# A change to a kernel

A Trainium2 kernel in raw Bass. Each change is traced through the code before it is run; then its result is given, and at the end why.

## The inputs

From the reference program:

~~~python
D_MODEL = 1024
BATCH = 1
SEQ = 512
DEPTH = 2
N_MEM = 256
EPS = 1e-6
HEAD_DIM = 128
RET_HEADS = D_MODEL // (2 * HEAD_DIM)
RET_DK = HEAD_DIM
RET_DV = HEAD_DIM
RET_CHUNK = 128
ROPE_BASE = 10000.0
HG_HEADS = D_MODEL // (2 * HEAD_DIM)
HG_DK = HEAD_DIM
HG_DV = HEAD_DIM
HG_CHUNK = 64
F_FLOOR = 1e-6
DSA_HEADS = D_MODEL // HEAD_DIM
DSA_HD = HEAD_DIM
DSA_BRANCHES = ((128, 1), (512, 4), (2048, 16))
DSA_BLOCK = 128
REL_BUCKETS = 32
REL_MAX_DIST = 2048
XA_HEADS = 4
XA_HD = D_MODEL // XA_HEADS
D_FF = ((8 * D_MODEL // 3 + 127) // 128) * 128
CONV_W = 3
N_EVEN = (DEPTH + 1) // 2
N_ODD = DEPTH // 2
EV_SIZES = (RET_HEADS * RET_DK, RET_HEADS * RET_DK, RET_HEADS * RET_DV, RET_HEADS * RET_DV,
            HG_HEADS * HG_DK, HG_HEADS * HG_DK, HG_HEADS * HG_DV, HG_HEADS * HG_DV)
EV_IN = sum(EV_SIZES)
EV_OUT = RET_HEADS * RET_DV + HG_HEADS * HG_DV
OD_IN = 3 * DSA_HEADS * DSA_HD
OD_OUT = DSA_HEADS * DSA_HD
HEAD_DIM_2 = 64
D_ATTN = D_MODEL // 2
def setup_inputs(seed=0):
    out = dict(first_inputs(seed))
    for name, value in second_inputs(seed + 1).items():
        if name != "x":
            out[name + "_2"] = value
    return out
def setup_inputs(seed=0):
    import zlib
    import numpy as np
    out = dict(_drawn_inputs(seed))
    spreads = {}
    factors = {'ev_ret_norm_g': 3.48,
     'ev_hg_norm_g': 3.3,
     'od_q_norm_g': 8.0,
     'od_k_norm_g': 8.0,
     'xa_norm_g': 8.0,
     'xa_mem_norm_g': 6.813,
     'xa_q_norm_g': 8.0,
     'xa_k_norm_g': 8.0,
     'ffn_conv_b': 4.454,
     'q_norm_g_2': 21.444,
     'k_norm_g_2': 8.0,
     'norm_ffn_g_2': 3.242,
     'pool_scale_2': 3.101}
    for name, (base, spread) in spreads.items():
        noise = np.random.default_rng([zlib.crc32(name.encode()), seed]).standard_normal(out[name].shape)
        drawn = base * np.exp(spread * noise) if base else spread * noise
        out[name] = jnp.asarray(drawn.astype(out[name].dtype))
    for name, factor in factors.items():
        out[name] = (out[name] * factor).astype(out[name].dtype)
    return out
~~~

## The kernel

This version passes the check below. Parts that the changes do not touch are left out, as marked.

~~~python
import contextlib
import math
import numpy as np
import concourse.bass as bass
from concourse import mybir
F32 = mybir.dt.float32
F32R = mybir.dt.float32r
I32 = mybir.dt.int32
ALU = mybir.AluOpType
ACT = mybir.ActivationFunctionType
AX = mybir.AxisListType
P = 128
S = 512
M = 256
D = 1024
KT = D // P
ST = S // P
FT = 22
EPS = 1e-6
F_FLOOR = 1e-6
MASKED = -1e30
UNIT = 2048
# ... lines 23 to 30 left out
PX_N = sum(n for _, n in PX.values())
P2 = {}
for _name, _n in (("mix", KT), ("q", 1), ("k", 1), ("cw", 6), ("ps", KT), ("ffn", KT)):
    P2[_name] = (sum(n for _, n in P2.values()), _n)
P2_N = sum(n for _, n in P2.values())
# ... lines 36 to 42 stand in the diff
PV_LAG = 5
HG_BLOCK = 4
def fox_row(r):
    return 2 * (r // 8) + r % 2, r % 8 // 2
E_W = 640
FW = 7 * 8 + P
CHAIN_2, CHAIN_P = 118, 12
def tables():
    t = np.arange(S, dtype=np.float32)
    half = P // 2
# ... lines 53 to 88 left out
        self.base, self.off = 0, 0
# ... lines 90 to 100 left out
        self.eng, self.sem = eng, chain_sem
        self.job = Pos()
        self.unit = Pos()
        self.piece = Pos()
        self.ar = Pos()
        self.sq = Pos()
        self.stat = Pos()
        self.bc = Pos()
        self.nrm = Pos()
        self.rw = Pos()
# ... lines 111 to 122 left out
    def link(self, ins):
        ins.then_inc(self.sem, 1)
        self.chain.off += 1
        self.eng.wait_ge(self.sem, self.chain.v)
    @contextlib.contextmanager
    def repeat(self, n, **per):
        before = {k: (pos.base, pos.off) for k, pos in self.all.items()}
# ... lines 130 to 134 left out
        for k, (base, off) in before.items():
# ... lines 136 to 139 left out
def program(nc, a, out, scratch):
    ctx = contextlib.ExitStack()
    with ctx:
        WS_T = 44
        base = (nc.sbuf_base + 31) // 32 * 32
        ws = ctx.enter_context(nc.sbuf_tensor("ws", [P, WS_T, S], F32))
        assert nc.sbuf_base - base == WS_T * S * 4
        wsr = nc.alloc_sbuf_tensor_at("wsr", [P, WS_T, S], F32R, offset=base)
        def sb(name, shape, dt=F32):
            return ctx.enter_context(nc.sbuf_tensor(name, shape, dt))
        def sem(name):
            return ctx.enter_context(nc.semaphore(name))
        x = sb("x", [P, KT, S])
        hH = sb("hH", [P, KT, S], F32R)
        hL = sb("hL", [P, KT, S], F32R)
        raw = sb("raw", [P, 2, UNIT])
        wH = sb("wH", [P, 2, UNIT], F32R)
        wL = sb("wL", [P, 2, UNIT], F32R)
        sq = sb("sq", [P, 2, 2, S])
        tn = sb("tn", [P, 2, S])
# ... lines 160 to 166 left out
        par1 = sb("par1", [P, 2, P1_N])
        parx = sb("parx", [P, PX_N])
        par2 = sb("par2", [P, 3, P2_N])
# ... lines 170 to 172 left out
        fb = sb("fb", [8, 3])
# ... lines 174 to 178 left out
        rsb = sb("rsb", [P, 32])
# ... lines 180 to 188 left out
        G = ctx.enter_context(nc.psum_tensor("G", [P, 4, S], F32))
        psS = ctx.enter_context(nc.psum_tensor("psS", [P, 2, S], F32))
        psT = ctx.enter_context(nc.psum_tensor("psT", [P, 2, S], F32))
        st = psS[:, 0, 0:64]
        QR, KR, V0, RG, SD, GQ, KEY, CUM, GI, GG, DEC, RST = 0, 4, 8, 12, 16, 19, 23, 27, 31, 35, 39, 43
        ROT = 16
        OS, XC, OS2 = QR, KR, KEY
        ZA, ZB, DD, SX2, SX1, RO = 0, 4, 8, 12, 16, 39
        MEMT, MH, ML, KX, MV, XQ, XP, XPT = 0, 4, 8, 12, 16, 20, 28, 32
        XOL, XOH = 0, 36
        OQ, OK, OV, OE, OP, OPT = 0, 8, 16, 24, 32, 36
        FQ, FK, FV, FP, CDEC, FNC, FPT, CX, CB, CC, PX_, PINV, PL = 0, 4, 8, 12, 42, 16, 24, 32, 34, 36, 38, 40, 42
        MG, GATE, MGH, MGL = 8, 16, 24, 32
# ... lines 202 to 209 left out
        at = 0
        for half in (8, 16, 32, 64, 128):
# ... lines 212 to 225 left out
        rb33 = ws[0:33, 31, 0:8]
        oh33 = ws[0:33, 19:23, :].rearrange("p a b -> p (a b)")[:, 0:3 * E_W].rearrange("p (b w) -> p b w", b=3)
        bb = ws[0:8, 23:27, :].rearrange("p a b -> p (a b)")[:, 0:3 * E_W].rearrange("p (b w) -> p b w", b=3)
        bm = ws[0:8, 27:29, :].rearrange("p a b -> p (a b)")[:, 0:E_W]
        bs = ws[0:8, 29:31, :].rearrange("p a b -> p (a b)")[:, 0:E_W]
        raw_in = [sem("raw_in0"), sem("raw_in1")]
        wh_ready, wl_ready = sem("wh_ready"), sem("wl_ready")
        job_done, job_free, piece_done = sem("job_done"), sem("job_free"), sem("piece_done")
        act_read = sem("act_read")
        sq_ready, sq_used = sem("sq_ready"), sem("sq_used")
        ms_ready, rs_ready = sem("ms_ready"), sem("rs_ready")
        diag_ready, rb_ready = sem("diag_ready"), sem("rb_ready")
        sum_ready, rh_ready, rl_ready = sem("sum_ready"), sem("rh_ready"), sem("rl_ready")
        taps_ready, prod_ready = sem("taps_ready"), sem("prod_ready")
        tn_ready, nh_ready, nl_ready = sem("tn_ready"), sem("nh_ready"), sem("nl_ready")
        s_done, mx_ready, p_exp, p_ready = sem("s_done"), sem("mx_ready"), sem("p_exp"), sem("p_ready")
        t_done, pt_ready = sem("t_done"), sem("pt_ready")
        x_in = [sem("x_in0"), sem("x_in1"), sem("x_in2"), sem("x_in3")]
        par_in, table_in = sem("par_in"), sem("table_in")
        mem_in, e_in, pinv_in = sem("mem_in"), sem("e_in"), sem("pinv_in")
        consts = sem("consts")
# ... lines 247 to 252 stand in the diff
        pv_done, pvh_ready, pv_free = sem("pv_done"), sem("pvh_ready"), sem("pv_free")
        c_out, c_in = sem("c_out"), [sem("c_in0"), sem("c_in1")]
# ... lines 255 to 259 left out
        b33_in, b33_mask = sem("b33_in"), sem("b33_mask")
        bias_sub, bias_exp, bias_sum, bias_ln, bias_row, bias_out = (
            sem("bias_sub"), sem("bias_exp"), sem("bias_sum"), sem("bias_ln"),
# ... lines 263 to 269 left out
        def col1(l, name, i, n=1):
            o = P1[name][0] + i
            return par1[:, l, o:o + n]
# ... lines 273 to 278 left out
        LAYER = dict(job=JOBS_2, unit=UNITS_2, sq=12, stat=6, bc=10, row=32, rw=16, sm=2, hd=FT // 2, piece=8,
                     lay=1, ar=14, mg=8, mh=4, pv=4)
# ... lines 281 to 293 stand in the diff
                    sp.dma_start(raw[:, j, :], a["units"][i * 2 + j]).then_inc(raw_in[j], 16)
            with sp.Fori(0, 2) as l:
                first = l * UNITS_2 + sum(UNITS_1)
                for n, of in enumerate(ORDER_2):
                    if n == 5:
                        sp.wait_ge(c_ready, l + 1)
                        sp.dma_start(scratch[:, 0:S], ws[0:8, CDEC, :]).then_inc(c_out, 16)
                        sp.wait_ge(c_out, l * 16 + 16)
                        for part, (h0, h1) in enumerate(((0, 2), (2, 8))):
                            sp.dma_start(ws[:, FNC + h0:FNC + h1, :],
                                         scratch[h0:h1, 0:S].unsqueeze(0).to_broadcast([P, h1 - h0, S]))\
                                .then_inc(c_in[part], 16)
                    sp.wait_ge(wl_ready, first + (n - 1))
                    sp.dma_start(raw[:, n % 2, :], a["units"][first + of]).then_inc(raw_in[n % 2], 16)
                with sp.Fori(len(ORDER_2) // 2, UNITS_2 // 2) as i:
                    for j in range(2):
                        sp.wait_ge(wl_ready, first + i * 2 + (j - 1))
                        sp.dma_start(raw[:, j, :], a["units"][first + i * 2 + j]).then_inc(raw_in[j], 16)
            for j in range(2):
                sp.wait_ge(wl_ready, N_UNITS + j - 1)
# ... lines 314 to 319 left out
        def _(pe):
            c = Counts(pe)
            def take_unit():
                pe.wait_ge(wl_ready, c.unit.v + 1)
            def take_job():
                pe.wait_ge(job_free, c.job.v + 1)
            def end_job(mm):
                mm.then_inc(job_done, 1)
                c.job.off += 1
# ... lines 329 to 335 left out
            def two_tiles(op, kts, ncol=256, a0=0, w=S, first=True, last=True, operand=None):
                for i, k in enumerate(kts):
                    if operand:
                        operand(k)
                    for t in range(2):
                        w0 = i * ncol + (a0 + t) * P
                        mm = passes(G[:, c.job.p * 2 + t, 0:w], w0, w0 + P, op, k, slice(0, w),
                                    first and i == 0, last and i == len(kts) - 1)
                return mm
            def plain(op, w=S, operand=None):
                take_unit()
                take_job()
                end_job(two_tiles(op, range(KT), w=w, operand=operand))
                c.unit.off += 1
# ... lines 350 to 385 left out
            def total():
                pe.wait_ge(sum_ready, c.sm.v + 1)
                wait(pe, ms_ready, c.stat.v)
                for tt in range(ST):
                    mm = pe.matmul(st[:, tt:tt + 1], sq[:, (c.sq.off + 3) % 2, 0, tt * P:tt * P + P], ones[:, 0:1],
                                   start=True, stop=True)
                mm.then_inc(sq_used, 1)
                c.sq.off += 4
                c.stat.off += 1
                c.sm.off += 1
            def spread(w=S, lo=0, hi=P, bank=None, o=None):
                pe.wait_ge(diag_ready, c.bc.v + 1)
                pe.matmul(psT[lo:hi, c.bc.p if bank is None else bank, 0:w] if o is None else o, ones[:, lo:hi],
                          diag[:, c.bc.p, 0:w], start=True, stop=True).then_inc(rb_ready, 1)
                c.bc.off += 1
            def residual(op, pieces=None, mem=False, operand=None):
                for jj in range(4):
                    if pieces is None:
                        plain(op, operand=operand if jj == 0 else None)
                    else:
                        take_job()
                        for n, kts in enumerate(pieces):
                            take_unit()
                            mm = two_tiles(op, kts, first=n == 0, last=n == len(pieces) - 1,
                                           operand=operand if jj == 0 else None)
# ... lines 411 to 416 left out
                    if mem and jj == 0:
                        for m in range(4):
# ... lines 419 to 433 stand in the diff
                pe.wait_ge(kv_ready, c.lay.v + 1)
                pe.wait_ge(ms_ready, c.stat.v)
# ... lines 436 to 457 left out
            h_op, m_op, a_op = (hH, hL), (mH, mL), (aH, aL)
# ... lines 459 to 463 left out
            def stored(jobs):
                def operand(k):
# ... lines 466 to 468 left out
            def ffn():
                first_jobs()
                with c.repeat(FT // 2 - 1, job=2, unit=2):
                    plain(h_op)
                    plain(h_op)
                def hidden(k):
                    if k % 2 == 0:
                        pe.wait_ge(ffn_ready, c.hd.v + (k // 2 + 2))
# ... lines 477 to 507 stand in the diff
                            h, jb = s_ // 4, s_ % 4
                            wait(pe, rp_ready, s_ - 1)
                            pe.matmul(psS[:, s_ % 2, 0:S - jb * P], ws[:, KR + h, jb * P:jb * P + P],
# ... lines 511 to 811 left out
        def _(act):
            c = Counts(act, act_chain)
            activation = nc.scalar.activation
            def split(done=job_done, count=None):
                g = c.unit
                act.wait_ge(raw_in[g.p], (g.base + (g.off - g.p)) * 8 + 16)
                if count is not None:
                    act.wait_ge(done, count)
                activation(wH[:, g.p, :], raw[:, g.p, :], ACT.Copy).then_inc(wh_ready, 1)
                g.off += 1
            def step(read=None, unit=True):
                act.wait_ge(job_done, c.job.v + 1)
                g = G[:, c.job.p * 2:c.job.p * 2 + 2, :]
                if read:
                    read(g)
                c.job.off += 1
                if unit:
                    split(job_done, c.job.v)
            def square(src, w=S):
                wait(act, sq_used, c.sq.v - 1)
                activation(sq[:, c.sq.p, :, 0:w], src, ACT.Square).then_inc(sq_ready, 1)
                c.sq.off += 1
            def store(dst, func):
                def read(g):
                    activation(dst, g, func).then_inc(act_read, 1)
                    c.ar.off += 1
                return read
            def heads(oH, w=S, src=None):
                for k in range(len(oH)):
                    act.wait_ge(tn_ready, c.nrm.v + 1)
                    activation(oH[k], src(k) if src else tn[:, k % 2, 0:w], ACT.Copy).then_inc(nh_ready, 1)
                    c.nrm.off += 1
# ... lines 844 to 897 left out
            def ffn(l, gain):
                def pair_step(i):
                    act.wait_ge(job_free, c.job.v + 3)
                    if l is not None:
                        for t in range(2):
                            ins = activation(sq[:, 0, t, :], tn[:, t, :], ACT.Identity,
                                             bias=par1[:, l, bass.ds(i * 2 + (P1["cb"][0] + t), 1)],
                                             scale=par1[:, l, bass.ds(i * 2 + (P1["cw"][0] + 2 * FT + t), 1)])
                        ins.then_inc(act_y, 1)
                    else:
                        activation(sq[:, 0], tn[:], ACT.Silu).then_inc(act_g, 1)
# ... lines 909 to 914 left out
                    activation(aH[:, bass.ds(i * 2, 2), :], sq[:, 1], ACT.Copy).then_inc(ffn_h, 1)
                    c.job.off += 1
                    c.hd.off += 1
                    split(job_done, c.job.v)
                with c.repeat(FT // 2, job=2, unit=2, hd=1) as i:
# ... lines 920 to 934 stand in the diff
                activation(bb, bb, ACT.Exp).then_inc(bias_exp, 1)
                act.wait_ge(lb_sub, 1)
                activation(lbt[:, 0:12], lbt[:, 0:12], ACT.Exp).then_inc(lb_exp, 1)
                act.wait_ge(bias_sum, 1)
                activation(bs, bs, ACT.Ln).then_inc(bias_ln, 1)
# ... lines 940 to 957 stand in the diff
                    act.wait_ge(ln_in, 1)
                    activation(flat(CUM, 4), flat(CUM, 4), ACT.Ln).then_inc(ln_ready, 1)
# ... lines 960 to 965 left out
                    activation(ws[:, RST, :], flat(CUM, 4).rearrange("p (n l) -> p n l", l=4)[:, :, 3], ACT.Exp)\
                        .then_inc(t4_ready, 1)
                    act.wait_ge(tn_ready, c.nrm.v + 4)
                    for h in range(4):
# ... lines 970 to 976 stand in the diff
                        if n < 28:
                            ins = activation(hsx1[:, h], b.rearrange("p (k q) -> p k q", q=P)[:, 0:2, :], ACT.Copy)
# ... lines 979 to 985 stand in the diff
                        act.wait_ge(job_free, c.job.v + 2)
                        square(ws[:, OS2 + 2 * m:OS2 + 2 * m + 2, :])
                    heads(h_tiles[4:8])
# ... lines 989 to 1042 left out
                def fill(s_):
                    if s_ in (2, 6):
                        half_square(0)
                    elif s_ in (4, 8):
                        half_square(1)
                    elif s_ >= 10 and s_ % 4 == 2:
                        c.job.off += 1
                    elif s_ >= 12 and s_ % 4 == 0:
                        c.job.off += 1
                        split(job_done, c.job.v)
                    elif s_ == 33:
                        half_gate(0)
# ... lines 1055 to 1064 left out
                def heads_out(m):
                    act.wait_ge(pv_done, c.pv.v + 1)
                    activation(wsr[:, FQ + m, :], G[:, 1 + 2 * (m % 2), :], ACT.Copy).then_inc(pvh_ready, 1)
                    c.pv.off += 1
# ... lines 1069 to 1112 left out
        def _(dve):
            c = Counts(dve, dve_chain)
            V = nc.vector
            def split():
                g = c.unit
                dve.wait_ge(wh_ready, g.v + 1)
                V.tensor_tensor(wL[:, g.p, :], raw[:, g.p, :], wH[:, g.p, :].bitcast(F32), ALU.subtract)\
                    .then_inc(wl_ready, 1)
                g.off += 1
# ... lines 1122 to 1135 left out
            def store(dst, form=lambda g: g, mul=None):
                def read(g):
                    if mul is None:
                        V.tensor_copy(dst, form(g)).then_inc(job_free, 1)
                    else:
                        V.tensor_scalar(dst, form(g), mul, None, ALU.mult).then_inc(job_free, 1)
                return read
# ... lines 1143 to 1148 left out
            def rstd(pairs, cols, count):
                c.sq.off += pairs
                dve.wait_ge(sq_used, c.sq.v)
                V.tensor_scalar(ms[:, 0:cols], st[:, 0:cols], 1.0 / count, EPS, ALU.mult, ALU.add).then_inc(ms_ready, 1)
                c.stat.off += 1
                dve.wait_ge(rs_ready, c.stat.v)
            def fold(m):
                a_, b_ = (c.sq.off + m) % 2, (c.sq.off + m + 1) % 2
                if m:
                    dve.wait_ge(sq_ready, c.sq.v + m + 1)
                    if m > 1:
                        dve.wait_ge(sq_used, c.sq.v + m - 1)
                    V.tensor_tensor(sq[:, a_], sq[:, a_], sq[:, b_], ALU.add).then_inc(sq_used, 1)
                if m == 3:
                    dve.wait_ge(sq_used, c.sq.v + 3)
                    V.tensor_tensor(sq[:, a_, 0, :], sq[:, a_, 0, :], sq[:, a_, 1, :], ALU.add).then_inc(sum_ready, 1)
                    c.sm.off += 1
            def by_token(dup):
                c.link(V.tensor_copy(rbc[:, 0:4 * dup].rearrange("p (t d) -> p t d", d=dup),
                                     rsb[:, 0:4].unsqueeze(2).to_broadcast([P, 4, dup])))
                c.link(V.tensor_tensor(rb2[:, 0:4 * dup], rbc[:, 0:4 * dup], rbc[:, 0:4 * dup], ALU.mult))
# ... lines 1170 to 1195 left out
            def tokens(dst, dup):
                def read(g):
                    for tt in range(ST):
                        ins = V.tensor_scalar(dst[:, tt, :], quarters(g)[:, tt, :], rbc[:, tt * dup:tt * dup + 1],
                                              None, ALU.mult)
                    ins.then_inc(job_free, 1)
                return read
            def scaled(dst):
                def read(g):
                    V.tensor_tensor(dst, g, rb_pair, ALU.mult).then_inc(job_free, 1)
# ... lines 1206 to 1212 left out
            def norm(src, gain, w=S, tiles=range(KT)):
                dve.wait_ge(rb_ready, c.bc.v)
                bank = (c.bc.off - 1) % 2
                for k in tiles:
                    wait(dve, nl_ready, c.nrm.v - 1)
                    V.scalar_tensor_tensor(tn[:, k % 2, 0:w], src(k), gain(k), psT[:, bank, 0:w], ALU.mult, ALU.mult)\
                        .then_inc(tn_ready, 1)
                    c.nrm.off += 1
# ... lines 1221 to 1301 left out
            def second_gains(params, forget):
                c.link(V.tensor_copy(pc[:], params.rearrange("p a b -> p (a b)")))
                V.tensor_copy(fbc[:], forget)
                V.tensor_scalar(gqk[:, 5:6], col2("q", 0), col2("k", 0), 64 ** -0.5, ALU.mult, ALU.mult)
            dve.sem_inc(job_free, 2)
            dve.sem_inc(ffn_ready, 1)
            V.memset(rb33[32:33, :], MASKED).then_inc(b33_mask, 1)
# ... lines 1309 to 1327 stand in the diff
                c.link(V.tensor_tensor(m4, m4, colx("lb", 8, 4), ALU.max))
                V.tensor_tensor(lbt[:, 0:12].rearrange("p (r h) -> p r h", r=3),
                                colx("lb", 0, 12).rearrange("p (r h) -> p r h", r=3),
                                m4.unsqueeze(1).to_broadcast([P, 3, 4]), ALU.subtract).then_inc(lb_sub, 1)
# ... lines 1332 to 1336 left out
            def bias_sums():
                dve.wait_ge(bias_exp, 1)
                c.link(V.tensor_tensor(bs, bb[:, 0, :], bb[:, 1, :], ALU.add))
                V.tensor_tensor(bs, bs, bb[:, 2, :], ALU.add).then_inc(bias_sum, 1)
                dve.wait_ge(lb_exp, 1)
                c.link(V.tensor_tensor(m4, lbt[:, 0:4], lbt[:, 4:8], ALU.add))
                c.link(V.tensor_tensor(m4, m4, lbt[:, 8:12], ALU.add))
                c.link(V.reciprocal(m4, m4))
                c.link(V.tensor_tensor(lb, lbt[:, 0:4], m4, ALU.mult))
# ... lines 1346 to 1366 stand in the diff
                            V.tensor_tensor(dst, g, rot_c.unsqueeze(1).to_broadcast([P, 2, S]), ALU.mult)
                            V.tensor_tensor(tn[p0], g[p1], rot_s[p1].unsqueeze(1).to_broadcast([64, 2, S]), ALU.mult)
                            ins = V.tensor_tensor(tn[p1], g[p0], rot_s[p0].unsqueeze(1).to_broadcast([64, 2, S]), ALU.mult)
                            ins.then_inc(job_free, 1)
# ... lines 1371 to 1409 stand in the diff
                            h, jb = s_ // 4, s_ % 4
                            w = S - jb * P
                            dve.wait_ge(rs_done, s_ + 1)
                            V.tensor_tensor(ws[:, SD + s_ % 3, 0:w], psS[:, s_ % 2, 0:w], ws[:, DEC + h, 0:w], ALU.mult)\
# ... lines 1414 to 1417 left out
                    for h in range(4):
                        dve.wait_ge(mean_done, h + 1)
                        V.scalar_tensor_tensor(ws[:, XC + h, :], psS[:, h % 2, :], -1.0 / P, ws[:, OS + h, :],
                                               ALU.mult, ALU.add).then_inc(xc_ready, 1)
                    def head_norm(src, gain, gate, to=None):
                        rstd(2, 16, P)
                        first = c.bc.off
                        diagonal(range(4))
                        for h in range(4):
                            if h < 3:
                                diagonal(range(4 * h + 4, 4 * h + 8))
                            dve.wait_ge(rb_ready, c.bc.v - (1 if h < 3 else 0))
                            o = ws[:, src + h, :]
                            c.link(V.scalar_tensor_tensor(o, o, gain(h), psT[:, (first + h) % 2, :], ALU.mult, ALU.mult))
                            if to is None:
                                wait(dve, nl_ready, c.nrm.v - 1)
                            V.tensor_tensor(tn[:, h % 2, :] if to is None else ws[:, to + h, :], o,
                                            ws[:, gate + h, :], ALU.mult).then_inc(tn_ready, 1)
                            c.nrm.off += 1
                    dve.wait_ge(ln_ready, 1)
                    for h in range(4):
                        ins = V.tensor_tensor_scan(ws[:, CUM + h, :], ws[:, RST, :], ws[:, CUM + h, :], 0.0,
# ... lines 1440 to 1446 stand in the diff
                        V.tensor_tensor(ws[:, ZA + h, :], ws[:, ZA + h, :], ws[:, GQ + h, :], ALU.mult)
                        V.tensor_tensor(ws[:, ZB + h, :], ws[:, ZB + h, :], ws[:, KEY + h, :], ALU.mult)\
                            .then_inc(hz_ready, 1)
# ... lines 1450 to 1457 left out
                    def grow(h, half):
# ... lines 1459 to 1465 left out
                        V.tensor_tensor(q1, q1, f0.to_broadcast([P, n, half]), ALU.mult).then_inc(hz_ready, 1)
                    for lev in range(7):
                        for h in range(4):
# ... lines 1469 to 1475 left out
                            if lev < 6:
                                b = psS[:, n % 2, :].rearrange("p (k q) -> p k q", q=P)
                                d = ws[:, DD + h, :].rearrange("p (k q) -> p k q", q=P)
                                if lev == 0:
                                    ins = V.tensor_tensor(d, b, hmask[:, 0:1, :].to_broadcast([P, 4, P]), ALU.mult)
                                else:
                                    wait(dve, hm_ready, n - 3)
                                    ins = V.copy_predicated(d, hmask[:, lev:lev + 1, :].bitcast(I32)
# ... lines 1484 to 1493 stand in the diff
                    by_token(1)
                    for j in range(12):
                        if j < 4:
                            step(squared(j, store(ws[:, OK + 2 * j:OK + 2 * j + 2, :])))
                        elif j < 8:
                            if j == 4:
                                rstd_raw(4, rsb, 1, P)
                                first = c.bc.off
# ... lines 1502 to 1506 left out
                        if 5 <= j <= 8:
                            dve.wait_ge(rb_ready, c.bc.v)
                            for h in (2 * j - 10, 2 * j - 9):
                                ins = V.tensor_tensor(ws[:, OK + h, :], ws[:, OK + h, :], psT[:, (first + h) % 2, :], ALU.mult)
# ... lines 1511 to 1567 left out
            with c.repeat(2, chain=CHAIN_2, **LAYER) as l:
# ... lines 1569 to 1586 left out
                def forget(g):
                    V.tensor_tensor(ft(3), g[0:8, 0, :], rbt[0:8, :], ALU.mult).then_inc(job_free, 1)
# ... lines 1589 to 1635 left out
                    def read(g):
                        for i in range(2):
                            tt = 2 * t + i
                            ins = V.tensor_scalar(ws[:, FV + tt, 256:512], g[:, i * 256:i * 256 + 256],
                                                  rbc[:, tt * 2:tt * 2 + 1], None, ALU.mult)
                        return ins
# ... lines 1642 to 1683 left out
                def heads_out(m):
                    dve.wait_ge(pv_done, c.pv.v + 1)
                    dve.wait_ge(pvh_ready, c.pv.v + 1)
                    V.tensor_tensor(wsr[:, FK + m, :], G[:, 1 + 2 * (m % 2), :], wsr[:, FQ + m, :].bitcast(F32),
                                    ALU.subtract).then_inc(pv_free, 1)
                    c.pv.off += 1
                for d in range(16 + 3):
                    if d < 16:
# ... lines 1692 to 1706 stand in the diff
                c.lay.off += 1
                def gates(first=0):
                    for jj in range(first, 4):
                        step(scaled(ws[:, GATE + 2 * jj:GATE + 2 * jj + 2, :]), unit=first == 0 or jj == 2)
                gates(2)
                for jj in range(4):
                    def pools(g):
                        dve.wait_ge(act_read, c.ar.v + 1)
                        c.ar.off += 1
                        for t in range(2):
                            ins = V.scalar_tensor_tensor(ws[:, MG + 2 * jj + t, :], g[:, t, :], col2("ps", 2 * jj + t),
                                                         ws[:, GATE + 2 * jj + t, :], ALU.mult, ALU.mult)
                        ins.then_inc(job_free, 1)
# ... lines 1720 to 1757 left out
        def _(pool):
# ... lines 1759 to 1768 left out
            def rstd(dst, cols):
                pool.wait_ge(ms_ready, c.stat.v + 1)
                W.tensor_tensor(dst[:, 0:cols], ms[:, 0:cols], neghalf[:].to_broadcast([P, cols]), ALU.pow)\
                    .then_inc(rs_ready, 1)
                c.stat.off += 1
            def tails(oH, oL, w=S, src=None):
                for k in range(len(oH)):
                    pool.wait_ge(nh_ready, c.nrm.v + 1)
                    W.tensor_tensor(oL[k], src(k) if src else tn[:, k % 2, 0:w], oH[k].bitcast(F32), ALU.subtract).then_inc(nl_ready, 1)
# ... lines 1778 to 1780 left out
            def norm(hs=h_h, ls=h_l, w=S):
                rstd(rsb, w // P)
                tails(hs, ls, w)
            def ffn():
                with c.repeat(FT // 2, hd=1) as i:
                    pool.wait_ge(ffn_h, c.hd.v + 1)
                    W.tensor_tensor(aL[:, bass.ds(i * 2, 2), :], sq[:, 1], aH[:, bass.ds(i * 2, 2), :].bitcast(F32),
                                    ALU.subtract).then_inc(ffn_ready, 1)
                    c.hd.off += 1
            def level_sums():
                pool.wait_ge(tn_ready, c.nrm.v + 4)
                pool.wait_ge(t4_ready, 1)
                for i, half in enumerate((8, 16, 32, 64, 128)):
                    if i:
# ... lines 1795 to 1801 stand in the diff
                        rstd(rsb, 16)
                        if m == 0:
# ... lines 1804 to 1862 left out
    part = w[k0 * P:k1 * P, c0:c1].reshape(k1 - k0, P, c1 - c0).transpose(1, 0, 2).reshape(P, -1)
# ... lines 1864 to 1871 left out
    half = w.shape[1] // 2
# ... lines 1873 to 1877 left out
    units = []
# ... lines 1879 to 1899 left out
    par1 = np.stack([np.concatenate(
        [_columns(i["mix_norm_g"][l]), _columns(i["xa_norm_g"][l]), _columns(i["xa_mem_norm_g"][l]),
         _columns(i["xa_q_norm_g"][l]), _columns(i["xa_k_norm_g"][l]), _columns(i["ffn_norm_g"][l]),
         _columns(i["ffn_conv_w"][l]), _columns(i["ffn_conv_b"][l])], 1) for l in range(2)], 1)
    parx = np.concatenate([_columns(i["ev_ret_norm_g"][0]), _columns(i["ev_hg_norm_g"][0]),
                           _columns(i["hg_lb_logits"]), _columns(i["od_q_norm_g"][0]), _columns(i["od_k_norm_g"][0])], 1)
    twice = lambda v: np.concatenate([v, v])
    par2 = np.stack([np.concatenate(
        [_columns(i["norm_mix_g_2"][l]), _columns(twice(i["q_norm_g_2"][l])), _columns(twice(i["k_norm_g_2"][l])),
         _columns(i["conv_w_2"][l]), _columns(i["pool_scale_2"][l]), _columns(i["norm_ffn_g_2"][l])], 1)
        for l in range(2)], 1)
    par2 = np.concatenate([par2, np.zeros((P, 1, P2_N), np.float32)], 1)
    fb = np.concatenate([i["forget_b_2"].T, np.zeros((8, 1), np.float32)], 1)
# ... lines 1913 to 1919 left out
    scratch = nc.dram_tensor("bias_rows", (8, P * (E_W + 1)), F32, kind="Internal").ap()
# ... lines 1921 to 1923 left out
~~~

## The check

Each version is built for the chip and then run in the instruction-level simulator with its race detector on. The run must end, and the outputs must be finite and agree with the reference within bounds. A version can fail by a data race, a semaphore race, a deadlock, NaN or inf, wrong values, a read of memory that it has not written, or a refusal by the build. The simulator fills memory that was never written with NaN and refuses most reads of bytes that still belong to an earlier tile. The race detector takes semaphore waits and drains, with what follows from them, as order. Queue order serves between TensorE's matmuls and transposes, except in the row-tile case below; on another engine it does not order a compute instruction's write after an earlier compute instruction's read, whatever the distance. It also counts as data races, when nothing orders them, two engines on one PSUM bank and 32-partition quadrant, reads included; two matmuls from different row tiles of one tiling mode into one bank and quadrant; and two Pool instructions in which different Q7 cores both read or both write the same 16 partitions, the cores being counted from each operand's start partition. A wait on an engine's compute instruction covers its earlier compute instructions. Most reads of SBUF or PSUM bytes last written under another tensor's name are refused, padding included.

## Change 1, to the kernel above

~~~diff
--- before.py
+++ after.py
@@ -36,7 +36,7 @@
 UNITS_1 = (70, 66)
 UNITS_2 = 64
 N_UNITS = sum(UNITS_1) + 2 * UNITS_2
-JOBS_1 = (72, 66)
+JOBS_1 = (70, 66)
 JOBS_2 = 74
 ORDER_2 = (0, 2, 4, 1, 3, 9, 5, 6, 7, 8, 11, 12, 13, 14, 10, 15)
 LAG = 3
@@ -247,6 +247,9 @@
         dve_chain, act_chain, pool_chain = sem("dve_chain"), sem("act_chain"), sem("pool_chain")
         kv_ready, keys_ready = sem("kv_ready"), sem("keys_ready")
         out_done = sem("out_done")
+        g_in, half_in, w0_round, w0_ready, rot_in = (sem("g_in"), sem("half_in"), sem("w0_round"), sem("w0_ready"),
+                                                     sem("rot_in"))
+        b_done, b_read = sem("b_done"), sem("b_read")
         rs_done, rp_ready = sem("rs_done"), sem("rp_ready")
         mean_done, xc_ready = sem("mean_done"), sem("xc_ready")
         fw_in, fw_ready, f_act, c_ready = sem("fw_in"), sem("fw_ready"), sem("f_act"), sem("c_ready")
@@ -281,13 +284,20 @@
         block = ctx.enter_context(nc.Block())
         @block.sync
         def _(sp):
-            for m in range(4):
+            half = UNIT // 2
+            def load_x(m):
                 sp.dma_start(x[:, 2 * m:2 * m + 2, :], a["x"][:, 2 * m:2 * m + 2, :]).then_inc(x_in[m], 16)
-            sp.dma_start(raw[:, 0, :], a["units"][0]).then_inc(raw_in[0], 16)
-            for dst, s_ in ((par1[:], a["par1"]), (parx[:], a["parx"]), (par2[:], a["par2"]), (fb[:], a["fb"]),
+            sp.dma_start(par1[:], a["par1"]).then_inc(g_in, 16)
+            load_x(0)
+            sp.dma_start(raw[:, 0, 0:half], a["units"][0][:, 0:half]).then_inc(half_in, 16)
+            load_x(1)
+            sp.dma_start(raw[:, 0, half:UNIT], a["units"][0][:, half:UNIT]).then_inc(raw_in[0], 16)
+            load_x(2)
+            load_x(3)
+            sp.dma_start(raw[:, 1, :], a["units"][1]).then_inc(raw_in[1], 16)
+            for dst, s_ in ((parx[:], a["parx"]), (par2[:], a["par2"]), (fb[:], a["fb"]),
                             (causal[:], a["causal"]), (hmask[:], a["hg_masks"])):
                 sp.dma_start(dst, s_).then_inc(par_in, 16)
-            sp.dma_start(raw[:, 1, :], a["units"][1]).then_inc(raw_in[1], 16)
             with sp.Fori(1, sum(UNITS_1) // 2) as i:
                 for j in range(2):
                     sp.wait_ge(wl_ready, i * 2 + (j - 1))
@@ -419,15 +429,23 @@
                             stats("all", m, ntt=2)
                     if mem and jj == 1:
                         spread(w=M)
-            def first_jobs(spread_out=True):
+            def first_jobs(spread_out=True, halves_in=False):
                 def first(k):
+                    if halves_in and k == 4:
+                        take_unit()
                     pe.wait_ge(rl_ready, c.rw.v + k + 1)
                     if k == KT - 1:
                         total()
                 def second(k):
                     if k == 2 and spread_out:
                         spread()
-                plain(h_op, operand=first)
+                if halves_in:
+                    pe.wait_ge(w0_ready, 1)
+                    take_job()
+                    end_job(two_tiles(h_op, range(KT), operand=first))
+                    c.unit.off += 1
+                else:
+                    plain(h_op, operand=first)
                 c.rw.off += 8
                 plain(h_op, operand=second)
             def attention(rows, nk, probs, score, pv, per_job, scores_read):
@@ -477,31 +495,31 @@
                 residual(a_op, operand=hidden, pieces=(range(0, 8), range(8, 16), range(16, 22)))
                 c.hd.off += FT // 2
             pe.wait_ge(consts, 5)
-            def bias_rows():
-                pe.wait_ge(b33_in, 32)
-                pe.wait_ge(b33_mask, 1)
-                take_job()
-                for b in range(2):
-                    mm = pe.matmul(G[0:8, c.job.p * 2 + b, :], rb33, oh33[:, b, 0:S], start=True, stop=True)
-                end_job(mm)
-                take_job()
-                pe.matmul(G[0:8, c.job.p * 2, :], rb33, oh33[:, 2, 0:S], start=True, stop=True)
-                for b in range(3):
-                    mm = pe.matmul(G[0:8, c.job.p * 2 + 1, b * P:b * P + P], rb33, oh33[:, b, S:E_W],
-                                   start=True, stop=True)
-                end_job(mm)
-            total()
-            spread()
+            def bias_rows(part):
+                if part == 0:
+                    pe.wait_ge(b33_in, 32)
+                    pe.wait_ge(b33_mask, 1)
+                    pe.wait_ge(ms_ready, c.stat.v)
+                    for b in range(2):
+                        mm = pe.matmul(psS[0:8, b, :], rb33, oh33[:, b, 0:S], start=True, stop=True)
+                else:
+                    pe.wait_ge(b_read, 1)
+                    pe.matmul(psS[0:8, 0, :], rb33, oh33[:, 2, 0:S], start=True, stop=True)
+                    for b in range(3):
+                        mm = pe.matmul(psS[0:8, 1, b * P:b * P + P], rb33, oh33[:, b, S:E_W], start=True, stop=True)
+                mm.then_inc(b_done, 1)
             for l in range(2):
                 if l == 0:
                     for j in range(12):
-                        if j in (4, 5):
+                        if j == 0:
+                            first_jobs(halves_in=True)
+                        elif j in (4, 5):
                             token_major(h_op)
-                        else:
-                            plain(h_op, operand=normed if j == 0 else None)
-                        if j == 1:
-                            bias_rows()
-                    c.nrm.off += 8
+                        elif j > 1:
+                            plain(h_op)
+                        if j in (2, 3):
+                            bias_rows(j - 2)
+                    pe.wait_ge(b_read, 2)
                     pe.wait_ge(job_free, c.job.v + 2)
                     for s_ in range(18):
                         if s_ < 16:
@@ -920,15 +938,29 @@
                     pair_step(i)
                 act.wait_ge(ffn_ready, c.hd.v + 1)
                 residual(pieces=True, gain=gain)
+            half = UNIT // 2
+            def chunk(m):
+                act.wait_ge(x_in[m], 16)
+                for k in (2 * m, 2 * m + 1):
+                    activation(hH[:, k, :], x[:, k, :], ACT.Identity, scale=col1(0, "mix", k)).then_inc(rh_ready, 1)
+                    c.rw.off += 1
+            act.wait_ge(g_in, 16)
+            chunk(0)
+            act.wait_ge(half_in, 16)
+            activation(wH[:, 0, 0:half], raw[:, 0, 0:half], ACT.Copy).then_inc(w0_round, 1)
+            square(x[:, 0:2, :])
+            chunk(1)
+            square(x[:, 2:4, :])
+            act.wait_ge(raw_in[0], 16)
+            activation(wH[:, 0, half:UNIT], raw[:, 0, half:UNIT], ACT.Copy).then_inc(wh_ready, 1)
+            c.unit.off += 1
+            for m in (2, 3):
+                chunk(m)
+                square(x[:, 2 * m:2 * m + 2, :])
+            act.dma_start(ws[:, ROT:ROT + 2, :], a["rotary"].rearrange("p (a b) -> p a b", b=S)).then_inc(rot_in, 16)
             act.dma_start(rb33[0:32, :], a["rel_bias"]).then_inc(b33_in, 16)
             act.dma_start(oh33, a["onehot"].rearrange("k (b w) -> k b w", b=3)).then_inc(b33_in, 16)
-            act.dma_start(ws[:, ROT:ROT + 2, :], a["rotary"].rearrange("p (a b) -> p a b", b=S)).then_inc(table_in, 16)
             act.dma_start(ws[:, DEC:DEC + 5, :], a["decay"].rearrange("p (a b) -> p a b", b=S)).then_inc(table_in, 16)
-            for m in range(4):
-                act.wait_ge(x_in[m], 16)
-                square(x[:, 2 * m:2 * m + 2, :])
-            split()
-            heads(h_tiles)
             split()
             def bias_exps():
                 act.wait_ge(bias_sub, 1)
@@ -940,18 +972,18 @@
                 act.wait_ge(bias_row, 1)
                 act.dma_start(scratch.rearrange("h (p w) -> h p w", w=E_W + 1)[:, :, 0:E_W],
                               bs.unsqueeze(1).to_broadcast([8, P, E_W])).then_inc(bias_out, 16)
+            def in_place(at, func):
+                act.wait_ge(job_free, c.job.v + 2)
+                store(ws[:, at:at + 2, :], func)(ws[:, at:at + 2, :])
             for l in range(2):
                 if l == 0:
                     for j in range(12):
+                        step()
                         if j in (6, 7):
-                            step(store(ws[:, RG + 2 * (j - 6):RG + 2 * (j - 6) + 2, :], ACT.Silu))
+                            in_place(RG + 2 * (j - 6), ACT.Silu)
                         elif j in (10, 11):
-                            step(store(ws[:, CUM + 2 * (j - 10):CUM + 2 * (j - 10) + 2, :], ACT.Sigmoid))
-                        else:
-                            step()
-                        if j == 1:
-                            c.job.off += 2
-                        elif j == 3:
+                            in_place(CUM + 2 * (j - 10), ACT.Sigmoid)
+                        if j == 3:
                             bias_exps()
                         elif j == 8:
                             act.wait_ge(bias_out, 16)
@@ -970,7 +1002,8 @@
                         activation(ws[:, ZA + h, :], ws[:, CUM + h, :], ACT.Exp)
                         activation(ws[:, ZB + h, :], ws[:, CUM + h, :], ACT.Exp, scale=-1.0).then_inc(he_exp, 1)
                     step()
-                    step(store(ws[:, GG:GG + 2, :], ACT.Silu))
+                    step()
+                    in_place(GG, ACT.Silu)
                     for n in range(24, 32):
                         act.wait_ge(hs_done, n + 1)
                         b, h = psS[:, n % 2, :], n % 4
@@ -979,7 +1012,8 @@
                         else:
                             ins = activation(ws[:, SX2 + h, :], b, ACT.Copy)
                         ins.then_inc(hc_ready, 1)
-                    step(store(ws[:, GG + 2:GG + 4, :], ACT.Silu))
+                    step()
+                    in_place(GG + 2, ACT.Silu)
                     heads(h_tiles[0:4], src=lambda k: ws[:, RO + k, :])
                     for m in range(2):
                         c.job.off += 1
@@ -1309,19 +1343,18 @@
             c.link(V.memset(halves[:], 0.0))
             V.memset(halves[0:64, 0:1], 1.0).then_inc(consts, 1)
             V.memset(halves[64:P, 1:2], 1.0).then_inc(consts, 1)
-            def bias_rows():
-                def whole(g):
-                    V.tensor_copy(bb[:, 0:2, 0:S], g[0:8]).then_inc(job_free, 1)
-                def rest(g):
-                    V.tensor_copy(bb[:, 2, 0:S], g[0:8, 0, :])
-                    V.tensor_copy(bb[:, :, S:E_W], g[0:8, 1, 0:3 * P].rearrange("p (b w) -> p b w", b=3))\
-                        .then_inc(job_free, 1)
-                step(whole, unit=False)
-                step(rest, unit=False)
-                dve.wait_ge(job_free, c.job.v + 2)
-                c.link(V.tensor_tensor(bm, bb[:, 0, :], bb[:, 1, :], ALU.max))
-                c.link(V.tensor_tensor(bm, bm, bb[:, 2, :], ALU.max))
-                V.tensor_tensor(bb, bb, bm.unsqueeze(1).to_broadcast([8, 3, E_W]), ALU.subtract).then_inc(bias_sub, 1)
+            def bias_rows(part):
+                dve.wait_ge(b_done, part + 1)
+                if part == 0:
+                    V.tensor_copy(bb[:, 0:2, 0:S], psS[0:8]).then_inc(b_read, 1)
+                else:
+                    V.tensor_copy(bb[:, 2, 0:S], psS[0:8, 0, :])
+                    V.tensor_copy(bb[:, :, S:E_W], psS[0:8, 1, 0:3 * P].rearrange("p (b w) -> p b w", b=3))\
+                        .then_inc(b_read, 1)
+                    dve.wait_ge(b_read, 2)
+                    c.link(V.tensor_tensor(bm, bb[:, 0, :], bb[:, 1, :], ALU.max))
+                    c.link(V.tensor_tensor(bm, bm, bb[:, 2, :], ALU.max))
+                    V.tensor_tensor(bb, bb, bm.unsqueeze(1).to_broadcast([8, 3, E_W]), ALU.subtract).then_inc(bias_sub, 1)
             m4, lb, oml = lbt[:, 12:16], lbt[:, 16:20], lbt[:, 20:24]
             def bounds():
                 c.link(V.tensor_tensor(m4, colx("lb", 0, 4), colx("lb", 4, 4), ALU.max))
@@ -1346,21 +1379,41 @@
                 c.link(V.tensor_scalar(oml, lb, -1.0, 1.0, ALU.mult, ALU.add))
                 dve.wait_ge(bias_ln, 1)
                 V.tensor_tensor(bs, bs, bm, ALU.add).then_inc(bias_row, 1)
-            for m in range(4):
-                fold(m)
+            half = UNIT // 2
+            def low(m):
+                dve.wait_ge(x_in[m], 16)
+                for k in (2 * m, 2 * m + 1):
+                    dve.wait_ge(rh_ready, c.rw.v + 1)
+                    V.scalar_tensor_tensor(hL[:, k, :], x[:, k, :], col1(0, "mix", k), hH[:, k, :].bitcast(F32),
+                                           ALU.mult, ALU.subtract).then_inc(rl_ready, 1)
+                    c.rw.off += 1
+            dve.wait_ge(g_in, 16)
+            low(0)
+            dve.wait_ge(w0_round, 1)
+            V.tensor_tensor(wL[:, 0, 0:half], raw[:, 0, 0:half], wH[:, 0, 0:half].bitcast(F32), ALU.subtract)\
+                .then_inc(w0_ready, 1)
+            low(1)
+            fold(1)
+            dve.wait_ge(wh_ready, 1)
+            V.tensor_tensor(wL[:, 0, half:UNIT], raw[:, 0, half:UNIT], wH[:, 0, half:UNIT].bitcast(F32), ALU.subtract)\
+                .then_inc(wl_ready, 1)
+            c.unit.off += 1
+            low(2)
+            fold(2)
+            low(3)
+            fold(3)
+            split()
             dve.wait_ge(consts, 5)
             rstd(4, ST, D)
             diagonal(range(ST))
-            split()
-            for m in range(4):
-                dve.wait_ge(x_in[m], 16)
-            dve.wait_ge(par_in, 96)
-            norm(lambda k: x[:, k, :], lambda k: col1(0, "mix", k))
-            split()
+            by_token(1)
+            dve.wait_ge(rot_in, 16)
+            dve.wait_ge(rb_ready, c.bc.v)
+            rot2 = ws[:, ROT:ROT + 2, :]
+            c.link(V.tensor_tensor(rot2, rot2, psT[:, 0, :].unsqueeze(1).to_broadcast([P, 2, S]), ALU.mult))
+            dve.wait_ge(par_in, 80)
             for l in range(2):
                 if l == 0:
-                    dve.wait_ge(table_in, 32)
-                    dve.wait_ge(nl_ready, c.nrm.v)
                     def rotary(dst):
                         def read(g):
                             p0, p1 = slice(0, 64), slice(64, P)
@@ -1371,39 +1424,48 @@
                             dve.wait_ge(job_free, c.job.v + 3)
                             c.link(V.tensor_tensor(dst, dst, tn[:], ALU.add))
                         return read
+                    rb0 = tn[:, 0, :]
+                    def by_rb(at):
+                        def read(g):
+                            V.tensor_tensor(ws[:, at:at + 2, :], g, rb0.unsqueeze(1).to_broadcast([P, 2, S]), ALU.mult)\
+                                .then_inc(job_free, 1)
+                        return read
                     def forget(jj):
-                        def read(g):
-                            f2, k2 = ws[:, CUM + 2 * jj:CUM + 2 * jj + 2, :], ws[:, KEY + 2 * jj:KEY + 2 * jj + 2, :]
-                            for t in range(2):
-                                h = 2 * jj + t
-                                ins = V.tensor_scalar(f2[:, t, :], f2[:, t, :], oml[:, h:h + 1], lb[:, h:h + 1],
-                                                      ALU.mult, ALU.add)
-                            ins.then_inc(job_free, 1)
-                            dve.wait_ge(job_free, c.job.v + 3)
-                            c.link(V.tensor_scalar(k2, f2, -1.0, 1.0, ALU.mult, ALU.add))
-                            c.link(V.tensor_scalar(f2, f2, F_FLOOR, None, ALU.max))
-                        return read
+                        dve.wait_ge(act_read, c.ar.v + 1)
+                        c.ar.off += 1
+                        f2, k2 = ws[:, CUM + 2 * jj:CUM + 2 * jj + 2, :], ws[:, KEY + 2 * jj:KEY + 2 * jj + 2, :]
+                        for t in range(2):
+                            h = 2 * jj + t
+                            ins = V.tensor_scalar(f2[:, t, :], f2[:, t, :], oml[:, h:h + 1], lb[:, h:h + 1],
+                                                  ALU.mult, ALU.add)
+                        c.link(ins)
+                        c.link(V.tensor_scalar(k2, f2, -1.0, 1.0, ALU.mult, ALU.add))
+                        c.link(V.tensor_scalar(f2, f2, F_FLOOR, None, ALU.max))
                     for j in range(12):
                         if j < 4:
                             o = (QR, KR)[j // 2] + 2 * (j % 2)
                             step(rotary(ws[:, o:o + 2, :]))
                         elif j in (4, 5):
-                            step(store(ws[:, V0:V0 + 4, (j % 2) * 256:(j % 2) * 256 + 256], quarters))
+                            step(tokens(ws[:, V0:V0 + 4, (j % 2) * 256:(j % 2) * 256 + 256], 1))
+                        elif j in (6, 7):
+                            step(by_rb(RG + 2 * (j - 6)))
+                            c.ar.off += 1
                         elif j in (8, 9):
-                            step(store(ws[:, GQ + 2 * (j - 8):GQ + 2 * (j - 8) + 2, :]))
-                        elif j in (10, 11):
-                            step(forget(j - 10), act_too=True)
+                            step(by_rb(GQ + 2 * (j - 8)))
                         else:
-                            step(None, act_too=True)
-                        if j == 1:
-                            bias_rows()
+                            step(by_rb(CUM + 2 * (j - 10)))
+                            forget(j - 10)
+                        if j in (2, 3):
+                            bias_rows(j - 2)
+                        if j == 2:
                             bounds()
                         elif j == 3:
+                            c.link(V.tensor_copy(rb0, psT[:, 0, :]))
                             bias_sums()
                         elif j == 7:
                             dve.wait_ge(bias_out, 16)
-                    dve.wait_ge(job_free, c.job.v + 2)
                     V.memset(tick[:], 0.0).then_inc(ln_in, 1)
+                    dve.wait_ge(table_in, 16)
                     n_out = 0
                     for s_ in range(17):
                         if s_ < 16:
@@ -1440,7 +1502,7 @@
                                                    ALU.mult, ALU.add)
                     ins.then_inc(scan_ready, 1)
                     head_norm(XC, lambda h: colx("ret", h), RG, RO)
-                    inputs = lambda n: store(ws[:, GI:GI + 4, n * 256:n * 256 + 256], quarters)
+                    inputs = lambda n: tokens(ws[:, GI:GI + 4, n * 256:n * 256 + 256], 1)
                     step(inputs(0))
                     for h in range(4):
                         dve.wait_ge(he_exp, h + 1)
@@ -1484,10 +1546,12 @@
                                                             .to_broadcast([P, 4, P]), b)
                                 ins.then_inc(hm_ready, 1)
                         if lev == 5:
-                            step(None, act_too=True)
-                    step(None, act_too=True)
+                            step(by_rb(GG))
+                    step(by_rb(GG + 2))
                     for m in range(2):
                         step(store(ws[:, OS2 + 2 * m:OS2 + 2 * m + 2, :]), unit=False)
+                    dve.wait_ge(act_read, c.ar.v + 2)
+                    c.ar.off += 2
                     head_norm(OS2, lambda h: colx("hg", h), GG)
                 else:
                     rstd(4, ST, D)
@@ -1692,15 +1756,15 @@
                         for r in (2 * d, 2 * d + 1):
                             dve.wait_ge(s_done, c.row.v + (r + 1))
                             row(r)
-                    if d in (6, 10, 14):
-                        heads_out((d - 6) // 4)
-                    fill(2 * d)
                     if d < 16:
                         for r in (2 * d, 2 * d + 1):
                             dve.wait_ge(p_exp, c.row.v + (r + 1))
                             c.link(V.reciprocal(rden[:, r % 4:r % 4 + 1], den[:, r % 4:r % 4 + 1]))
                             V.tensor_scalar(probs(r), probs(r), rden[:, r % 4:r % 4 + 1], None, ALU.mult)\
                                 .then_inc(p_ready, 1)
+                    if d in (6, 10, 14):
+                        heads_out((d - 6) // 4)
+                    fill(2 * d)
                     fill(2 * d + 1)
                 heads_out(3)
                 c.row.off += 32
@@ -1795,7 +1859,7 @@
                         pool.wait_ge(tb_ready, i)
                     pair = sums[half // 2].rearrange("p h (n two) -> p h n two", two=2)
                     W.tensor_tensor(sums[half], pair[:, :, :, 0], pair[:, :, :, 1], ALU.mult).then_inc(tb_ready, 1)
-            norm()
+            rstd(rsb, ST)
             for l in range(2):
                 if l == 0:
                     for m in range(2):
~~~

### Trace

1. The diff in order.
   - `JOBS_1` goes from 72 to 70. Seven semaphores are added.
   - SP: par1 moves to `g_in`, unit 0 loads in halves (`half_in`, `raw_in[0]`), and `par_in` covers five DMAs.
   - PE: `first_jobs(halves_in=True)` replaces the opening total, spread and normed job. Bias rows move from G to psS.
   - ACT: writes hH as x·gain, rounds unit 0 in halves, and gains `in_place`.
   - DVE: writes hL, scales ROT by rb, keeps rb in `tn[:, 0]`, gains `by_rb` and a new `forget`, and uses `tokens` for V and GI. GG is now stored by DVE.
   - DVE part 2: reciprocal and `p_ready` precede `heads_out` and `fill(2d)`.
   - Pool: the opening `norm()` becomes `rstd(rsb, ST)`.

2. SP counts. parx, par2, fb, causal and hmask give 5·16 = 80, matching `wait_ge(par_in, 80)`. par1 is waited on through `g_in` by ACT and DVE before col1. The second half of unit 0 raises `raw_in[0]` to 16. The next load of slot 0 (i=1, j=0) needs `wl_ready` ≥ 1, raised only by the second-half subtract. That subtract comes after the first-half one on DVE and after ACT's `wh_ready`. Slot 0 is therefore free.

3. Do the halves fit the PE order? `two_tiles` uses `w0 = i*256 + t*P`, so k=0..3 touches columns 0..1023, exactly half. `w0_ready` ≥ 1 precedes the job, and at k=4 `take_unit` waits for `wl_ready` ≥ 1 with `c.unit.v` = 0. Each k waits for `rl_ready` ≥ k+1. hH is read by DVE only after `rh_ready`, so the `rl_ready` wait covers both tensors. All three counters of rw advance by 8.

4. Squares and a possible start-up cycle.
   - Squares 0 and 1 fill slots 0 and 1. fold(1) waits for `sq_ready` 2, writes slot 1, and makes `sq_used` 1. Square 2 waits for that and takes slot 0. fold(2) makes it 2, square 3 takes slot 1, and fold(3) makes it 3 and raises `sum_ready`.
   - `total` reads slot (0+3)%2 = 1 and makes `sq_used` 4, which DVE's `rstd(4, ...)` waits for.
   - ACT gives chunk 0, half, square 0, chunk 1, square 1, second half, chunk 2, square 2, chunk 3, square 3. DVE consumes in the same order. ACT's only waits on DVE are `sq_used` 1 and 2, and both come from folds that need earlier ACT work.
   - PE job 1 needs `wl_ready` 2 from DVE's `split()`, issued before `rstd`. Its k=2 spread needs `diag_ready`, issued before DVE waits on `rb_ready`. No cycle.

5. Can the bias matmuls hit st in psS bank 0? Part 0 waits `ms_ready` ≥ `c.stat.v` = 1, so DVE has read st. Part 1 waits `b_read` 1, the completion of the two-bank copy. The scores wait `b_read` 2, raised by the second of the two copies, which covers the first. DVE waits for `b_done` before each read. No bank is shared at one time.

6. Reused ws tiles.
   - oh33 (19..22) is overwritten by GQ at j=8, after `b_done` 2.
   - bs (29, 30) is overwritten by CUM at j=11, after the `bias_out` wait at j=7.
   - bb (23..26) becomes KEY at j=10, after `bias_exp` and the sums.
   - ROT is read by DVE after `rot_in`, and its scaling is linked before rotary reads it.
   - Decay keeps one `table_in` DMA, and 16 is waited for before the DEC reads.

7. Does rb survive in `tn[:, 0]`? At j=3 rotary's last add on tn is linked, then the copy from `psT[:, 0]` is linked. The first spread used bank 0 since bc was 0, and PE writes no further spread before that copy: jobs 4 to 11 need `job_free`, and the later norm spreads need DVE diagonals. The first `head_norm` passes RO as `to`, so it writes ws, not tn. The second writes tn only after `by_rb(GG + 2)`. Is that write ordered after DVE's earlier read? ACT's `in_place(GG + 2)` waits for that job's `job_free`, and DVE then waits for `act_read`. Ordered.

8. ACT in place. After `step()` for job j, `c.job.v` = j+1 and the wait is j+3, which is the initial 2 plus j+1 frees. Hence `by_rb` has landed. act_read counts are RG 2, CUM 2, GG 2 on ACT. DVE adds 2 unwaited, then waits 3 and 4 in forget, then +2. RG is covered by the wait for 3. Both sides end at 6. ACT's `ln_in` follows linked writes of CUM, so the removed `job_free` wait is replaced by those links.
   - GG: DVE frees it after level 5, before level 6. ACT's in_place precedes n=24, the first n of level 6, so neither waits on later work of the other. Any earlier users of tiles 35..38 would stand in lines left out.

9. Values. Rotary is linear, so multiplying both tables by rb equals normalising first. V and GI are token-major and multiply by `rbc[:, tt]`. `by_token(1)` fills rbc[0:4], and `head_norm` overwrites rsb but not rbc. RG, GG and CUM are scaled before Silu or Sigmoid, and GQ is scaled too. No job of the twelve is missed.

10. Other counters. The tn, nh and nl counts drop 8 together on PE, ACT, DVE and Pool. Pool's `rstd(rsb, ST)` still answers stat 1. The two bias jobs vanish on PE, ACT and DVE, matching 70.

11. Moved softmax block. Per d, DVE now waits for `p_exp` 2d+2 before `fill(2d)`. Could ACT need DVE's `fill(2d)` before that exp? ACT's visible fills wait for job_done and for raw_in. Those splits come every four rows, two units deep, so the DVE split they need lies in an earlier fill. `heads_out` on ACT waits only for `pv_done`, over rows whose `p_ready` came earlier. ACT's loop order and half_square are in lines left out, so this closes on printed lines only. The chain count per layer is unchanged. A rewrite of rden[r%4] four rows later follows linked reciprocals, whose waits cover the earlier scalar reads.

12. Forecast. No printed line gives a fault. The riskiest new access is rb held in `tn[:, 0]` through GG, closed by the first head_norm's `to=RO` and by the `act_read` wait before the second. The residual risks are the unseen fill bodies and any prior readers of GG's tiles. The version is expected to pass.

Verdict before the run: it passes the check (chance of passing: 80 in 100).

### Result

The version passed the check. It also gave the right result on a Trainium2 chip.

## Why change 1 passed

A near version failed with a data race:

~~~text
RaceCondition: Single-core race (core 0)
READ(ws) without proper synchronization with prior op WRITE(ws) which is Activation instruction #37, but this READ is only synchronized with Activation instructions through #36.
Prior Instruction I-10346 : ACT Activation wait:S[job_free]>=13 out=[dt.float32@ws_set+13824:[[22528, 128], [1, 1024]]] in=[dt.float32@ws_set+13824:[[22528, 128], [1, 1024]], 0, 1, 0] func=ActivationFunctionType.Sigmoid  update:S[act_read]++1
[cut]
~~~

From that version to this one:

~~~diff
--- before.py
+++ after.py
@@ -1450,4 +1450,5 @@
                         elif j in (6, 7):
                             step(by_rb(RG + 2 * (j - 6)))
+                            c.ar.off += 1
                         elif j in (8, 9):
                             step(by_rb(GQ + 2 * (j - 8)))
@@ -1550,6 +1551,6 @@
                     for m in range(2):
                         step(store(ws[:, OS2 + 2 * m:OS2 + 2 * m + 2, :]), unit=False)
-                    dve.wait_ge(act_read, c.ar.v + 4)
-                    c.ar.off += 4
+                    dve.wait_ge(act_read, c.ar.v + 2)
+                    c.ar.off += 2
                     head_norm(OS2, lambda h: colx("hg", h), GG)
                 else:
~~~

The easiest place to break is the shared count `act_read`. ACT now raises it after each in-place activation. Each wait must therefore name the right increment.

In the first layer ACT raises it twice for RG (Silu), then twice for CUM (Sigmoid), then twice for GG. DVE does not need the RG results at once, but its counter must still pass them. `c.ar.off += 1` in the `j in (6, 7)` branch does that. At j=10 `forget(0)` then waits for 3, the first Sigmoid, and at j=11 for 4. The later `dve.wait_ge(act_read, c.ar.v + 2)` waits for 6, which covers GG.

The near version lacks the two additions. Its `forget(0)` waits for only 1, already met by the first RG Silu. The message names the writer: a Sigmoid with `S[job_free]>=13` on `ws_set+13824`. 13824 / 512 = 27 is CUM, and 11 + 2 = 13 is the wait of j=10. The reader is not printed; likely it is the `tensor_scalar` in `forget(0)`. Its final `+ 4` still reached 6, so only the two `forget` waits were short.

The deciding rule comes from the code's counts together with the message: a read that relies on a shared count must wait for a count raised by the writer itself, by a later compute instruction of its engine, or by what follows a wait or an explicit drain that covers the writer.

The trace in hindsight. Step 8 decided it: "DVE adds 2 unwaited, then waits 3 and 4 in forget" recounts correctly, and both sides end at 6. The near version's message shows that those two additions are needed. Steps 3, 4, 5 and 7 also hold when recounted: half a unit is columns 0 to 1023, `sq_used` reaches 4 after `total`, and `b_read` reaches 2 before the scores.

Step 8 left any prior users of GG's tiles to left-out lines, and step 11 did so with ACT's loop order and the half fills. The pass settles both for the simulator: no race and no deadlock was found. The separate chip run gave the right result. Step 6 does not mention `bm` in tiles 27 and 28, overwritten by CUM at j=10. `bm` is last read before `bias_row`, and the `bias_out` wait at j=7 covers that.

To carry over. When a change makes one engine raise a shared semaphore for results that the other engine does not wait on at once, count every increment in order and check that the waiting side's counter also advances past the unwaited ones before its next wait.
